# A change to a kernel

A Trainium2 kernel in Tile. Each change is traced through the code before it is run; then its result is given, and at the end why.

## The inputs

From the reference program:

~~~python
D_MODEL = 1024
BATCH = 1
SEQ = 256
DEPTH = 2
HEAD_DIM = 64
N_HEADS_MIX = 4
W_MIX = N_HEADS_MIX * HEAD_DIM
N_MIXERS = 4
QBLK = 128
ROPE_THETA = 500000.0
ROPE_DIMS = HEAD_DIM // 4
EPS = 1e-6
NEG = -1e30
BIG = 1e30
NSA_CMP_LEN = 32
NSA_CMP_STRIDE = 16
NSA_CMP_HIDDEN = 2 * HEAD_DIM
NSA_SEL_LEN = 64
NSA_TOPN = 16
NSA_WINDOW = 512
DIL_CONFIGS = ((128, 1), (512, 4), (2048, 16))
FOX_BIAS_INIT = 2.0
D_FF = 2816
N_EXPERTS = 8
TOP_K = 2
N_DENSE_LAYERS = (DEPTH + 1) // 2
N_MOE_LAYERS = DEPTH // 2
IN_SIZES = (W_MIX, 6 * HEAD_DIM, 3 * N_HEADS_MIX, 3 * W_MIX, 3 * W_MIX, 3 * W_MIX, N_HEADS_MIX, N_MIXERS * D_MODEL)
IN_COLS = sum(IN_SIZES)
POS_OFFSET_MAX = 4096
kernel_name = 'hybrid_nsa_dilated_stickbreak_fox_moe'
~~~

The reference program's inputs, by name, type and shape:

~~~text
x: float32 [1, 256, 1024]
c: float32 [1, 1024]
positions: int32 [1, 256]
w_ada: float32 [2, 1024, 6144]
b_ada: float32 [2, 6144]
norm_mix: float32 [2, 1024]
norm_ffn: float32 [2, 1024]
w_in: float32 [2, 1024, 7056]
qk_gain: float32 [2, 8, 64]
nsa_pe_k: float32 [2, 32, 64]
nsa_pe_v: float32 [2, 32, 64]
nsa_ck_w1: float32 [2, 2048, 128]
nsa_ck_w2: float32 [2, 128, 64]
nsa_cv_w1: float32 [2, 2048, 128]
nsa_cv_w2: float32 [2, 128, 64]
fox_bias: float32 [2, 4]
w_branch: float32 [2, 4, 256, 1024]
w_out: float32 [2, 1024, 1024]
ffn_w1: float32 [1, 1024, 2816]
ffn_w3: float32 [1, 1024, 2816]
ffn_w2: float32 [1, 2816, 1024]
router_w: float32 [1, 1024, 8]
moe_w1: float32 [1, 8, 1024, 2816]
moe_w3: float32 [1, 8, 1024, 2816]
moe_w2: float32 [1, 8, 2816, 1024]
~~~

## The kernel

This version passes the check below. Parts that the changes do not touch are left out, as marked.

~~~python
import math
from collections import deque
from contextlib import ExitStack
import numpy as np
import concourse.bass as bass
import concourse.tile as tile
from concourse import mybir
from concourse._compat import with_exitstack
F32 = mybir.dt.float32
F32R = mybir.dt.float32r
I32 = mybir.dt.int32
U32 = mybir.dt.uint32
AF = mybir.ActivationFunctionType
OP = mybir.AluOpType
AX = mybir.AxisListType
PSUM = bass.MemoryType.PSUM
P = 128
D = 1024
S = 256
L = 2
KD = D // P
NH = 4
DH = 64
FF = 2816
# ... lines 25 to 30 stand in the diff
ADA_MIX = (((0, 2), (0, 4), (0, 3)), ((1, 4), (1, 3)))
ADA_FFN = ((1, 1), (1, 0))
STEP_MIX = (14.0, 18.0)
# ... lines 34 to 76 left out
def _consts():
# ... lines 78 to 101 left out
    put("iota", np.arange(256)[None, :])
    put("sel", (i[:, None] % 32) == np.arange(32)[None, :])
    inv = np.float32(500000.0) ** (-np.arange(0, 16, 2, dtype=np.float32) / np.float32(16))
    put("inv", inv[None, :])
    put("iota8", np.arange(8)[None, :])
    return c
class Stream:
    def __init__(self, clk, plan):
        self.clk, self.plan = clk, plan
        self.free = deque()
        self.lanes = {}
        self.loaded = {}
        self.nload = 0
        self.index = {}
        self.pieces = []
# ... lines 117 to 123 stand in the diff
        self.done = {}
        self.wring = deque()
        self.look = -1
        self.limit = {}
        self.naux = 0
    def add_slots(self, pool, names, last=None):
        for n in names:
            self.limit[n] = len(self.plan) if last is None else self.index[last]
            self.free.append((pool, n))
# ... lines 133 to 139 stand in the diff
        return self.lanes.setdefault(name, (deque(), deque()))
    def request(self, key, ap, lane="aux"):
        self.lane(lane)[0].append((key, ap))
        self.issue()
    def move(self, lane, last=None):
        free = self.lane(lane)[1]
        while free:
            self.add_slots(free[0][0], [free.popleft()[1]], last)
    def _load(self, key, ap, name, slot, free):
        t = slot[0].tile([P, CH], F32, name=name, tag=slot[1])
# ... lines 150 to 153 left out
        if self.plan[-1][0] == key:
# ... lines 155 to 159 left out
    def issue(self):
# ... lines 161 to 165 left out
        while self.nload < len(self.plan):
# ... lines 167 to 172 left out
            key, ap = self.plan[self.nload]
            self._load(key, ap, f"raw{self.nload}", self.free.popleft(), self.free)
            self.nload += 1
    def _release(self, key):
        _, _, slot, free = self.loaded.pop(key)
        free.append(slot)
        self.issue()
    def ensure(self, upto):
        while self.nsplit < min(upto, len(self.pieces)):
            key, h = self.pieces[self.nsplit]
            if key not in self.loaded:
# ... lines 184 to 196 stand in the diff
            self.done[self.nsplit] = (wh[:, :hn], wl[:, :hn])
            if h == 1:
                self._release(key)
            self.nsplit += 1
    def presplit(self, key, n=2):
        self.ensure(self.at[(key, 0)] + n)
    def half(self, key, h):
        p = self.at[(key, h)]
        self.ensure(p + 1)
        return self.done.pop(p)
    def halves(self, key):
        p = self.at[(key, 0)]
        for h in range(2):
            self.ensure(p + h + 1 + self.look)
            yield self.done.pop(p + h)
# ... lines 212 to 217 left out
    def raw(self, key):
        t, n = self.loaded[key][:2]
        return t[:, :n]
    def raw_done(self, key):
        self._release(key)
class Clock:
# ... lines 224 to 228 left out
        self.bufs = {}
        self.last = 0.0
# ... lines 231 to 233 left out
    def box(ap):
# ... lines 235 to 237 left out
        lo = hi = ap.offset % row if row > 1 else 0
        for st, n in q[1:]:
# ... lines 240 to 244 left out
    def tile(self, ap):
        n = ap.name
        if n not in self.tiles:
            acc = {}
            t = ap.tensor
            tag = getattr(t, "tag", None)
            if tag is not None:
                h = self.bufs.setdefault(tag, [])
                k = t.tag_meta.bufs
                if len(h) >= k:
                    acc[(0, P, 0, 1 << 30, None, True)] = max(self.tiles[h[-k]].values(), default=0.0)
                h.append(n)
            self.tiles[n] = acc
        return self.tiles[n]
# ... lines 259 to 275 left out
    def note(self, eng, op, outs, ins, tiled):
# ... lines 277 to 283 left out
        if op == "dma_start":
            self.t[eng] = start + 0.05
            if eng == "sy":
                self.bus = max(self.bus, start + 1.3) + outs[0].nbytes() / 360e3
                end = self.bus + 1.9
            else:
                end = start + 4.0
        else:
            end = self.t[eng] = start + self.cost(eng, op, outs[0], ins, tiled)
# ... lines 293 to 298 left out
        self.last = max(self.last, end)
# ... lines 300 to 317 left out
                self.clk.note(self.name, op, o, i, "tile_position" in kw)
            return r
        return call
class Weave:
# ... lines 322 to 327 left out
    def add(self, gen, first=False):
        self.threads.insert(0 if first else len(self.threads), [gen, 0.0, None])
# ... lines 330 to 332 left out
    def _step(self, th, force=False):
        gen, ready, wait = th
        t = self.clk.t
        if wait is not None and wait != "sync":
# ... lines 337 to 348 left out
        th[2] = None
        self.clk.last = 0.0
# ... lines 351 to 355 left out
        th[1] = max(th[1], self.clk.last + 0.1)
# ... lines 357 to 380 left out
        self.back = set()
# ... lines 382 to 392 left out
        while self.tail in self.back:
# ... lines 394 to 396 left out
def trunk(ctx, tc, A):
    nc = tc.nc
    clk = Clock(nc)
    pe, dv, sc, gp, sy = clk.pe, clk.dv, clk.sc, clk.gp, clk.sy
    ctx.enter_context(tc.manual_schedule())
    cpool = ctx.enter_context(tc.tile_pool(name="cpool", bufs=1))
    rpool = ctx.enter_context(tc.tile_pool(name="rpool", bufs=1))
    wpool = ctx.enter_context(tc.tile_pool(name="wpool", bufs=1))
    sm = ctx.enter_context(tc.tile_pool(name="sm", bufs=2))
    mb = ctx.enter_context(tc.tile_pool(name="mixb", bufs=1))
    psx = ctx.enter_context(tc.tile_pool(name="psx", bufs=3, space=PSUM))
    psm = ctx.enter_context(tc.tile_pool(name="psm", bufs=2, space=PSUM))
    pst = ctx.enter_context(tc.tile_pool(name="pst", bufs=2, space=PSUM))
    psa = ctx.enter_context(tc.tile_pool(name="psa", bufs=1, space=PSUM))
    def bank(pool, name, tag):
        return pool.tile([P, 512], F32, name=name, tag=tag)
    px = lambda name: bank(psx, name, "x")
    pm = lambda name: bank(psm, name, "m")
    pt = lambda name: bank(pst, name, "t")
    wv = Weave(clk)
    wv.bank = (pt("t0").tensor.tag, 2)
    pa = lambda name: bank(psa, name, "a")
    def acc_banks(name):
        return [px(f"{name}{b}") for b in range(3)] + [pa(f"{name}3")]
    plan = []
    def ko(w):
        return w.rearrange("(k p) n -> p k n", p=P)
    def add(key, ap):
        plan.append((key, ap))
    def ada_ap(key):
        _, l, s, j = key
# ... lines 428 to 461 left out
    ffn_items = with_lag([(("w1", 0, j), ("w3", 0, j)) for j in range(NF)], [("w2", 0, j) for j in range(NF)])
    pairs = [(e, j) for e in range(NE) for j in range(NF)]
    moe_items = with_lag([(("e13", e, j, 0), ("e13", e, j, 1)) for e, j in pairs], [("e2", e, j) for e, j in pairs])
    order = []
    for l in range(L):
        order += [("in", l, j) for j in range(12)] + mixf[l] + [("wo", l, j) for j in range(4)]
        order += ffn_items if l == 0 else moe_items
# ... lines 469 to 475 stand in the diff
    xT = cpool.tile([P, KD, S], F32, name="xT")
    bada = cpool.tile([P, L, 48], F32, name="bada")
    nrm = cpool.tile([P, 2, L, KD], F32, name="nrm")
# ... lines 479 to 481 left out
    posi = kp.tile([P, 2], I32, name="posi")
# ... lines 483 to 491 left out
    bp = bc.enter_context(tc.tile_pool(name="begin", bufs=1))
# ... lines 493 to 496 left out
        for s_ in (1, 0):
# ... lines 498 to 510 left out
    ident = C("ident")
    idr = cpool.tile([P, P], F32R, name="idr")
    def rsqrt(y, t, a):
        dv.tensor_scalar(t.bitcast(I32), a.bitcast(I32), 1, None, op0=OP.logical_shift_right)
        dv.tensor_scalar(y.bitcast(I32), t.bitcast(I32), -1.0, float(0x5F3759DF), op0=OP.mult, op1=OP.add)
        for _ in range(3):
# ... lines 517 to 519 left out
    def mm3(out, ah, al, bh, bl, start, stop):
        pe.matmul(out, ah, bh, start=start, stop=False)
        pe.matmul(out, ah, bl, start=False, stop=False)
        pe.matmul(out, al, bh, start=False, stop=stop)
    cact = cpool.tile([P, KD], F32, name="cact")
    sc.activation(cact, cT, AF.Tanh, scale=0.5)
    dv.scalar_tensor_tensor(cact, cact, 1.0, cT, op0=OP.add, op1=OP.mult)
    dv.tensor_scalar(cact, cact, 0.5, None, op0=OP.mult)
# ... lines 528 to 542 left out
    for s_ in range(2):
# ... lines 544 to 551 left out
    def ada_cols(q, fill=lambda: warm(WARM[0])):
        ps = pa(f"ada0{q}")
# ... lines 554 to 564 left out
        ps = pt(f"adas{q}")
# ... lines 566 to 602 left out
    class Gap:
# ... lines 604 to 609 left out
        def fill(self, n=1):
            for _ in range(n):
                if self.j == 0:
                    self.ps = px(f"adag{self.l}{self.s}")
                key = ("ada", self.l, self.s, self.j)
                w = st.raw(key).rearrange("p (k n) -> p k n", k=2)
                for k in range(2):
                    ada_mm(self.ps[:, 0:256], w[:, k], 2 * self.j + k, self.j == 0 and k == 0, self.j == 3 and k == 1)
                st.raw_done(key)
                self.j += 1
        def end(self):
            yield "sync"
            while self.j < 4:
                yield self.fill()
                yield "sync"
            row = sm.tile([P, 512], F32, name=f"adarow{self.l}{self.s}", tag="sq", bufs=3)[:, 0:256]
            dv.tensor_copy(row, self.ps[:, 0:256])
            yield "sync"
            ada_mod(self.l, self.s, row)
    def rope_tables():
# ... lines 630 to 634 left out
        kk = bp.tile([P, 2, 8], F32, name="kk")
        big = 12582912.0
        dv.tensor_scalar(kk, ang, 1.0 / (2 * math.pi), big, op0=OP.mult, op1=OP.add)
        dv.tensor_scalar(kk, kk, -big, None, op0=OP.add)
        rest = 2 * math.pi
        for bits in (6, 15, 24, None):
            cpart = np.float32(rest if bits is None else math.floor(rest * 2 ** bits) / 2 ** bits)
            rest -= float(cpart)
            dv.scalar_tensor_tensor(ang, kk, -float(cpart), ang, op0=OP.mult, op1=OP.add)
        lim = 3.1415925
        r2 = bp.tile([P, 2, 8], F32, name="r2")
        dv.tensor_scalar(kk, ang, math.pi / 2, None, op0=OP.is_gt)
        dv.tensor_scalar(r2, ang, math.pi / 2, None, op0=OP.add)
        dv.scalar_tensor_tensor(r2, kk, -2 * math.pi, r2, op0=OP.mult, op1=OP.add)
        dv.tensor_scalar(ang, ang, lim, -lim, op0=OP.min, op1=OP.max)
# ... lines 650 to 657 stand in the diff
            self.sq = []
        def feed(self, dp):
            sq = sm.tile([P, 512], F32, name=f"sq{self.tag}{dp}", tag="sq", bufs=3)
            sc.activation(sq, xT[:, 2 * dp:2 * dp + 2, :].rearrange("p a t -> p (a t)"), AF.Square)
            if dp == 1:
                gp.tensor_tensor(self.sq[0], self.sq[0], sq, op=OP.add)
            else:
                self.sq.append(sq)
            if dp == 3:
                self.ps = pm(f"nps{self.tag}")
                for n, sq in enumerate(self.sq):
                    for a in range(2):
                        for i in range(2):
                            pe.matmul(self.ps[:, i:i + 1], sq[:, a * S + i * P:a * S + (i + 1) * P], C("ones", 0, 1),
                                      start=(n + a + i == 0), stop=(n + a + i == 4))
        def feed_all(self):
            sq = [sm.tile([P, 512], F32, name=f"sq{self.tag}{n}", tag="sq", bufs=3) for n in range(3)]
# ... lines 675 to 685 left out
        def stats(self, fill=lambda: None):
# ... lines 687 to 705 left out
        def tiles(self, ds, l, which, each=None):
# ... lines 707 to 713 left out
            def first(d):
                if d % 2 == 0:
                    self.u2 = sm.tile([P, 512], F32, name=f"u{self.tag}{d}", tag="sq", bufs=3)
# ... lines 717 to 734 left out
        def finish(self, l, which, each=None):
            self.tiles(range(KD), l, which, each)
    def feat_part(ps, w, h, ks):
        wh, wl = (v.rearrange("p (k n) -> p k n", k=4) for v in w)
        for k in ks:
            for t in range(2):
                kk = h * 4 + k
                mm3(ps[:, t * S:(t + 1) * S], wh[:, k, t * P:(t + 1) * P], wl[:, k, t * P:(t + 1) * P],
                    hh[:, kk, :], hl[:, kk, :], start=(kk == 0 and t == 0), stop=(kk == KD - 1 and t == 1))
    def tok_part(ps, w, h, ks, n=256):
        wh, wl = (v.rearrange("p (k n) -> p k n", k=4) for v in w)
        for i in range(2):
            for k in ks:
                kk = h * 4 + k
# ... lines 749 to 760 left out
    def acc_chunk(key, ps4, xh, xl, first, then=None, mid=None):
# ... lines 762 to 778 left out
    def mixer(l, mb, mp, pre):
# ... lines 780 to 789 left out
        merged = mb.tile([P, KD, S], F32, name="merged")
# ... lines 791 to 799 left out
        def evac_tok(ps, c0, n):
            v = ps.rearrange("p (i n) -> p i n", i=2)
            a, b = c0, c0 + n
            if a < NQK:
                e = min(b, NQK)
                sc.activation(qk[:, :, a:e], v[:, :, 0:e - a], AF.Copy)
                sq = mp.tile([P, 2, 256], F32, name="qsq", tag="t2k", bufs=2)
# ... lines 807 to 894 left out
                Pm = mp.tile([P, 1552], F32, name="P" + name, tag="Pm", bufs=2)
# ... lines 896 to 939 left out
            Pm = mp.tile([P, 1552], F32, name="P" + name, tag="Pm", bufs=2)
# ... lines 941 to 991 left out
        def pv(mi, name, parts, extra=None):
# ... lines 993 to 1014 left out
            oh = mb.tile([P, 512], F32R, name="oh" + name, tag="oh", bufs=2)
# ... lines 1016 to 1039 left out
        def compress_hidden(kv):
# ... lines 1041 to 1043 left out
            for r in range(4):
                for g in range(4):
                    j = 4 * r + g
                    pe.matmul(ps[32 * g:32 * (g + 1), 0:P], blk[:, j, :], w[:, j, :], start=(r == 0), stop=(r == 3),
                              tile_position=(0, 32 * g))
# ... lines 1049 to 1263 left out
        half = {}
# ... lines 1265 to 1290 left out
        for it in mixf[l]:
# ... lines 1292 to 1298 left out
            else:
                mi = it[2]
                wv.until(lambda: mi in oT)
                oh, ol, kt = oT.pop(mi)
# ... lines 1303 to 1337 left out
        mh = mb.tile([P, 512], F32R, name=f"mh{l}{j}", tag="oh", bufs=2)
        ml = mb.tile([P, 512], F32R, name=f"ml{l}{j}", tag="ol", bufs=2)
        mv = merged[:, 2 * j:2 * j + 2, :].rearrange("p a t -> p (a t)")
        sc.activation(mh, mv, AF.Copy, scale=0.5)
        dv.scalar_tensor_tensor(ml, mv, 0.5, mh.bitcast(F32), op0=OP.mult, op1=OP.subtract)
# ... lines 1343 to 1352 left out
    def ffn(fp, norm_next, gap):
        banks = acc_banks("f2")
        acts = {}
        wv.add(ada_thread(ADA_FFN, STEP_FFN), True)
        def up(j):
# ... lines 1358 to 1372 left out
        def down(j):
            ah, al = acts.pop(j)
            last = j == NF - 1
            if last:
                wv.until(lambda: not wv.threads)
            acc_chunk(("w2", 0, j), banks, [ah[:, 0:S], ah[:, S:512]], [al[:, 0:S], al[:, S:512]], j == 0,
                      residual(banks, mod[(0, 5)], norm_next, gap) if last else None)
        for j in range(NF):
            up(j)
            if j:
                down(j - 1)
        down(NF - 1)
    def moe(fp, nf, gap, consts):
        ohs = sm.tile([P, D], F32R, name="ohs", tag="adarow", bufs=1)
        ohv = ohs[:, 0:512].rearrange("p (a e s) -> p a e s", a=2, e=2)
        cste, rw = consts
        us, iota = cste[:, 0:P], cste[:, P:]
        rwh = fp.tile([P, KD, NE], F32R, name="rwh")
# ... lines 1391 to 1403 stand in the diff
        flips = {}
        def flip(d):
            for (i, n), ps in flips.items():
                pe.matmul(ps[:, d % 4 * P:(d % 4 + 1) * P], (hh, hl)[n][:, d, i * P:(i + 1) * P], idr, start=True,
                          stop=True)
        def flipped(b):
            for (i, n), ps in flips.items():
                sc.activation((th, tl)[n][:, i, b * 512:(b + 1) * 512], ps, AF.Copy)
        def each(d):
            if d == 0:
                for i, n, bank_ in ((0, 0, px), (0, 1, px), (1, 0, pa), (1, 1, pt)):
                    flips[(i, n)] = bank_(f"tt{i}{n}")
            mm3(rl[0:NE, 0:S], rwh[:, d, :], rwl[:, d, :], hh[:, d, :], hl[:, d, :], start=(d == 0), stop=(d == KD - 1))
            if d < 4:
                flip(d)
        nf.finish(1, 1, each)
        flipped(0)
        lgT = sm.tile([P, 512], F32, name="lgT", tag="sq", bufs=3)[0:NE, 0:S]
        dv.tensor_copy(lgT, rl[0:NE, 0:S])
        lg = pm("lg")
        for i in range(2):
# ... lines 1425 to 1430 stand in the diff
        i8 = fp.tile([P, 2, 8], U32, name="i8")
        f8 = fp.tile([P, 2, 8], F32, name="f8")
        for i in range(2):
# ... lines 1434 to 1437 left out
        m1 = fp.tile([P, 2, NE], F32, name="m1")
        m2 = fp.tile([P, 2, NE], F32, name="m2")
        msk = fp.tile([P, 2, NE], F32, name="msk")
        gat = fp.tile([P, 2, NE], F32, name="gat")
        pos = fp.tile([P, 2, NE], F32, name="pos")
        w = fp.tile([P, 2, 2], F32, name="gw")
        io = iota[:, S:S + NE][:, None, :].to_broadcast([P, 2, NE])
        for c, mk in enumerate((m1, m2)):
            dv.tensor_tensor(mk, io, f8[:, :, c:c + 1].to_broadcast([P, 2, NE]), op=OP.is_equal)
        dv.tensor_tensor(msk, m1, m2, op=OP.add)
        ps = pm("pos")
        pe.matmul(ps[:, 0:8], us, msk[:, 0], start=True, stop=True)
# ... lines 1450 to 1465 stand in the diff
            dv.reciprocal(w[:, :, 0:1], w[:, :, 0:1])
            dv.tensor_tensor(w[:, :, 1:2], w[:, :, 1:2], w[:, :, 0:1], op=OP.mult)
            for i in range(2):
                dv.tensor_scalar(m1[:, i], m1[:, i], w[:, i, 0:1], None, op0=OP.mult)
                dv.scalar_tensor_tensor(gat[:, i], m2[:, i], w[:, i, 1:2], m1[:, i], op0=OP.mult, op1=OP.add)
# ... lines 1471 to 1509 stand in the diff
                yh = mb.tile([P, 512], F32R, name=f"yh{tag}{n}", tag="oh", bufs=2)
                yl = mb.tile([P, 512], F32R, name=f"yl{tag}{n}", tag="ol", bufs=2)
                sc.activation(yh, banks[n], AF.Copy, scale=gs[:, 0:1])
# ... lines 1513 to 1527 stand in the diff
                            sc.activation(t2[:, t * S:(t + 1) * S], ps[:, t * S:(t + 1) * S], AF.Copy,
                                          scale=mod[(1, 5)][:, 2 * b + t:2 * b + t + 1])
                        o = xT[:, 2 * b:2 * b + 2, :].rearrange("p a t -> p (a t)")
                        dv.tensor_tensor(o, o, t2, op=OP.add)
                    else:
                        for t in range(2):
                            d = 2 * b + t
                            dv.scalar_tensor_tensor(xT[:, d, :], ps[:, t * S:(t + 1) * S], mod[(1, 5)][:, d:d + 1],
# ... lines 1536 to 1610 stand in the diff
            for e in range(NE):
# ... lines 1612 to 1618 stand in the diff
                for b in range(2):
                    ps = pt(f"gx{e}{b}")
                    for j in range(4):
                        d = b * 4 + j
                        for n, (src, i) in enumerate([(s_, i_) for s_ in (th, tl) for i_ in range(2)]):
                            pe.matmul(ps[:, j * P:(j + 1) * P], src[:, i, d * P:(d + 1) * P], ohv[:, i, e % 2],
                                      start=(n == 0), stop=(n == 3))
                    dv.tensor_copy(Xx[:, b * 4:(b + 1) * 4, :].rearrange("p a s -> p (a s)"), ps)
                yb = [px(f"xy{e}{n}") for n in range(2)]
                for j in range(NF):
                    ws = []
                    for c in range(2):
                        wt = rpool.tile([P, CH], F32, name=f"xw13{e}_{j}{c}", tag=f"r{c}")
                        sy.dma_start(wt, A["moe_w13"][0, e, j, c])
                        ws.append(wt.rearrange("p (k n) -> p k n", k=4))
                    w2t = fp.tile([P, CH], F32, name=f"xw2{e}_{j}", tag="f11")
                    sy.dma_start(w2t.rearrange("p (k n) -> p k n", k=2), ko(A["moe_w2"][0, e, j * 256:(j + 1) * 256]))
                    for t in range(2):
# ... lines 1637 to 1643 stand in the diff
                        a = s
                        sc.activation(s[:, 0:P], ps[:, 0:P], AF.Silu)
                        dv.tensor_tensor(s[:, 0:P], s[:, 0:P], ps[:, P:2 * P], op=OP.mult)
                        for n in range(2):
                            pe.matmul(yb[n], a[:, 0:P], w2t[:, t * 1024 + n * 512:t * 1024 + (n + 1) * 512],
                                      start=(j == 0 and t == 0), stop=(j == NF - 1 and t == 1))
                yy = scale_y(yb, gs, f"x{e}")
                for f in scatter_steps(yy, ohT, f"x{e}", True):
# ... lines 1652 to 1659 left out
        ps = {n: px(n) for n in ("pcq", "pck", "pt0")}
# ... lines 1661 to 1702 left out
    for l in range(L):
        nf = Norm(f"f{l}")
        with ExitStack() as mc:
            mp = mc.enter_context(tc.tile_pool(name=f"mix{l}", bufs=1, reuse_waits="tile"))
            merged, half = mixer(l, mb, mp, pre if l == 0 else {})
        if l == 1:
            kc.close()
        with ExitStack() as fc:
            fp = fc.enter_context(tc.tile_pool(name=f"ffn{l}", bufs=1, reuse_waits="tile"))
            last = ("w2", 0, NF - 1) if l == 0 else None
            st.add_slots(fp, [f"f{l}{i}" for i in range(NX[l])], last)
            st.add_halves(fp, [f"f{l}{i}" for i in range(NWX[l])], last)
            st.lane("gap")[1].extend((fp, f"g{l}{i}") for i in range(4))
            if l == 1:
                consts = [fp.tile([P, NCST - NCST2], F32, name="cste"), fp.tile([P, KD, NE], F32, name="rw")]
                sy.dma_start(consts[0], A["cst"][:, NCST2:])
                sy.dma_start(consts[1], A["router_w"])
            g1 = Gap(2 * l)
# ... lines 1721 to 1731 stand in the diff
                n2 = Norm("m1")
                g2 = Gap(1)
                g2.load()
                ffn(fp, n2, g2)
                dbg("dbg_ffn0")
                st.presplit(("in", 1, 0))
                n2.stats(lambda: g2.fill(FILL[1][1]))
                g2.fill(FILL[1][2])
                st.lane("gap")[1].clear()
                n2.finish(1, 0)
                wv.add(g2.end(), True)
            else:
                moe(fp, nf, g1, consts)
def host_arrays(inputs):
# ... lines 1746 to 1759 left out
    a["b_ada"] = np.ascontiguousarray(f["b_ada"].reshape(L, 48, P).transpose(2, 0, 1))
    a["norms"] = np.stack([f[n].reshape(L, KD, P).transpose(2, 0, 1) for n in ("norm_mix", "norm_ffn")], axis=1)
# ... lines 1762 to 1764 left out
    full = np.concatenate([w[:, :, :t0], w[:, :, nt:]], axis=2)
    a["w_in"] = cols(full, full.shape[2] // 256)
    tail = w[:, :, t0:nt].reshape(L, KD, P, nt - t0).transpose(0, 2, 1, 3)
    a["w_in_tail"] = np.ascontiguousarray(tail).reshape(L, P, KD * (nt - t0))
    a["qk_gain"] = f["qk_gain"]
    kv = lambda n: np.stack([f[n.format(c)] for c in "kv"], axis=1)
    a["nsa_pe"] = kv("nsa_pe_{}").reshape(L, 2, 16, 2, DH).transpose(3, 4, 0, 1, 2).reshape(P, L, 2, 16)
    a["nsa_w2"] = kv("nsa_c{}_w2").transpose(2, 0, 1, 3)
    for n in ("nsa_ck_w1", "nsa_cv_w1", "fox_bias", "w_branch", "w_out", "ffn_w2", "moe_w2"):
# ... lines 1774 to 1781 stand in the diff
def kernel(**inputs):
    import concourse.bacc as _bacc
    from concourse.bass_utils import run_bass_kernel_spmd as _run
# ... lines 1785 to 1790 left out
    aps["out"] = nc.dram_tensor("out_0", (P, KD, S), F32, kind="ExternalOutput").ap()
# ... lines 1792 to 1794 left out
    o = np.asarray(r.results[0]["out_0"])
    return np.ascontiguousarray(o.transpose(1, 0, 2).reshape(D, S).T).reshape(1, S, D)
~~~

## The check

Each version is built for the chip and then run in the instruction-level simulator with its race detector on. The run must end, and the outputs must be finite and agree with the reference within bounds. A version can fail by a data race, a semaphore race, a deadlock, NaN or inf, wrong values, a read of memory that it has not written, or a refusal by the build. The simulator fills memory that was never written with NaN and refuses most reads of bytes that still belong to an earlier tile. Tile gives a tile its slot at its first write; tiles of one tag take their slots in the order in which the code first writes them, while other ready work may be reordered; a deadlock over slots is found when the kernel is built.

## Change 1, to the kernel above

~~~diff
--- before.py
+++ after.py
@@ -25,6 +25,8 @@
 NF = FF // 256
 NE = 8
 SLOTS = 128
+BASE, MORE = 64, 32
+RAW = ("e13", "e2")
 NEG = -1e30
 EPS = 1e-6
 CH = 2048
@@ -117,7 +119,8 @@
         for ci, (key, ap) in enumerate(plan):
             assert key not in self.index, key
             self.index[key] = ci
-            self.pieces += [(key, 0), (key, 1)]
+            if key[0] not in RAW:
+                self.pieces += [(key, 0), (key, 1)]
         self.pieces[1:3] = self.pieces[2:0:-1]
         self.at = {p: i for i, p in enumerate(self.pieces)}
         self.nsplit = 0
@@ -133,7 +136,7 @@
         self.issue()
     def add_halves(self, pool, names, last=None):
         for n in names:
-            self.limit["wh" + n] = len(self.plan) if last is None else self.index[last]
+            self.limit["w" + n] = len(self.plan) if last is None else self.index[last]
             self.wring.appendleft((pool, n))
             self.look += 1
     def lane(self, name):
@@ -184,13 +187,13 @@
                 break
             t, n = self.loaded[key][:2]
             hn = n // 2
-            while self.limit["wh" + self.wring[0][1]] < self.index[key]:
+            while self.limit["w" + self.wring[0][1]] < self.index[key]:
                 self.wring.popleft()
                 self.look -= 1
             pool, tag = self.wring[0]
             self.wring.rotate(-1)
-            wh = pool.tile([P, CH // 2], F32R, name=f"wh{self.nsplit}", tag="wh" + tag)
-            wl = pool.tile([P, CH // 2], F32R, name=f"wl{self.nsplit}", tag="wl" + tag)
+            w = pool.tile([P, CH], F32R, name=f"w{self.nsplit}", tag="w" + tag)
+            wh, wl = w[:, :CH // 2], w[:, CH // 2:]
             src = t[:, h * hn:(h + 1) * hn]
             self.clk.sc.activation(wh[:, :hn], src, AF.Copy)
             self.clk.dv.tensor_tensor(wl[:, :hn], src, wh[:, :hn].bitcast(F32), op=OP.subtract)
@@ -469,7 +472,7 @@
     for it in order:
         add_item(it)
     st = Stream(clk, plan)
-    NSLOT, NWH, NWX, NX = 3, 4, (0, 0), (4, 5)
+    NSLOT, NWH, NWX, NX = 3, 4, (0, 0), (4, 4)
     st.add_halves(wpool, [str(i) for i in range(NWH)])
     cst = cpool.tile([P, NCST0], F32, name="cst")
     cT = cpool.tile([P, KD], F32, name="cT")
@@ -650,8 +653,8 @@
         dv.tensor_scalar(r2, r2, lim, -lim, op0=OP.min, op1=OP.max)
         sc.activation(sin, ang, AF.Sin)
         sc.activation(cos, r2, AF.Sin)
-    hh = cpool.tile([P, KD, S], F32R, name="hh")
-    hl = cpool.tile([P, KD, S], F32R, name="hl")
+    hh = cpool.tile([P, KD, S], F32R, name="hh", tag="hh")
+    hl = cpool.tile([P, KD, S], F32R, name="hl", tag="hl")
     class Norm:
         def __init__(self, tag):
             self.tag = tag
@@ -1391,13 +1394,12 @@
         rwl = fp.tile([P, KD, NE], F32R, name="rwl")
         sc.activation(rwh, rw, AF.Copy)
         dv.tensor_tensor(rwl, rw, rwh.bitcast(F32), op=OP.subtract)
-        xe = mb.tile([P, 2, KD, SLOTS], F32R, name="xe", tag="merged")
-        half = lambda e: 0 if e % 2 == 0 else 1 + e // 2 % 2
         def X(e):
-            if half(e) == 2:
-                return xe[:, 0], xe[:, 1]
-            c = slice(half(e) * SLOTS, (half(e) + 1) * SLOTS)
-            return hh[:, :, c], hl[:, :, c]
+            if e not in xs:
+                n = "hh" if e // 2 % 2 == 0 else "hl"
+                xs[e] = xs[e + 1] = cpool.tile([P, KD, S], F32, name=f"x{e}", tag=n)
+            return xs[e][:, :, e % 2 * SLOTS:(e % 2 + 1) * SLOTS]
+        xs = {}
         th = fp.tile([P, 2, D], F32R, name="th")
         tl = fp.tile([P, 2, D], F32R, name="tl")
         rl = pm("rl")
@@ -1425,6 +1427,8 @@
             pe.transpose(lg[:, i * 8:(i + 1) * 8], lgT[:, i * P:(i + 1) * P], C("ident", 0, NE)[0:NE, :])
         st.move("gap")
         st.move("aux")
+        st.add_slots(wpool, [f"w{i}" for i in range(NWH)])
+        st.add_slots(mb, ["merged"])
         for d in range(4, KD):
             flip(d)
         t8 = fp.tile([P, 2, 8], F32, name="t8")
@@ -1450,16 +1454,17 @@
         pe.matmul(ps[:, 8:16], C("ones"), msk[:, 0], start=True, stop=False)
         pe.matmul(ps[:, 8:16], us, msk[:, 1], start=False, stop=True)
         dv.tensor_scalar(pos, msk, -1000.0, 1000.0, op0=OP.mult, op1=OP.add)
-        st.presplit(("e13", 0, 0, 1), 2)
         flipped(1)
         dv.tensor_tensor(pos, pos, ps[:, 0:16].rearrange("p (i e) -> p i e", i=2), op=OP.add)
         cnt = fp.tile([P, 2], F32, name="cnt")
         cnti = fp.tile([P, 1], I32, name="cnti")
+        cnte = fp.tile([P, NE], I32, name="cnte")
         def gates():
             for i in range(2):
                 pe.matmul(ps[:, 16:24], C("ones"), msk[:, i], start=i == 0, stop=i == 1)
             dv.tensor_reduce(cnt[:, 0:1], ps[:, 16:24], axis=AX.X, op=OP.max)
             dv.tensor_copy(cnti, cnt[:, 0:1])
+            dv.tensor_copy(cnte, ps[:, 16:24])
             dv.tensor_tensor(w[:, :, 1:2], t8[:, :, 1:2], t8[:, :, 0:1], op=OP.subtract)
             sc.activation(w[:, :, 1:2], w[:, :, 1:2], AF.Exp)
             dv.tensor_scalar(w[:, :, 0:1], w[:, :, 1:2], 1.0, None, op0=OP.add)
@@ -1471,39 +1476,55 @@
         def onehot(e, off):
             dv.tensor_tensor(ohv, iota[:, off:off + SLOTS][:, None, None, :].to_broadcast([P, 2, 2, SLOTS]),
                              pos[:, :, e:e + 2][:, :, :, None].to_broadcast([P, 2, 2, SLOTS]), op=OP.is_equal)
-        def flip_oh(e, tag, res):
+        def columns(e, tag, lo, n):
+            o = fp.tile([P, 2, P], F32R, name=f"oc{tag}", tag="oc")
+            dv.tensor_tensor(o.rearrange("p i (c n) -> p i c n", n=n),
+                             iota[:, lo:lo + n][:, None, None, :].to_broadcast([P, 2, P // n, n]),
+                             pos[:, :, e:e + 1][:, :, :, None].to_broadcast([P, 2, P // n, n]), op=OP.is_equal)
+            return o
+        def flip_oh(e, tag, res, lo=0, n=BASE):
             def f():
+                oh = columns(e, f"{tag}{e}", lo, n)
                 ps = pt(f"rt{tag}{e}")
                 for i in range(2):
-                    pe.matmul(ps[:, i * P:(i + 1) * P], ohv[:, i, e % 2], idr, start=True, stop=True)
+                    pe.matmul(ps[:, i * P:(i + 1) * P], oh[:, i], idr, start=True, stop=True)
                 for i in range(2):
-                    pe.matmul(ps[:, S:S + 1], ohv[:, i, e % 2].bitcast(F32), gat[:, i, e:e + 1], start=(i == 0),
-                              stop=(i == 1))
-                ohT = ohs[:, 512 + e % 2 * S:512 + (e % 2 + 1) * S]
+                    pe.matmul(ps[:, S:S + 1], oh[:, i].bitcast(F32), gat[:, i, e:e + 1], start=(i == 0), stop=(i == 1))
+                ohT = ohs[:, 512:512 + S]
                 gs = fp.tile([P, 1], F32, name=f"gs{tag}{e}", tag="gs", bufs=2)
                 sc.activation(ohT, ps[:, 0:S], AF.Copy)
                 dv.tensor_copy(gs, ps[:, S:S + 1])
                 res["ohT"], res["gs"] = ohT, gs
             return f
+        def flip_more(e, res):
+            def f():
+                res["gso"] = fp.tile([P, 2], F32, name=f"gso{e}", tag="gso", bufs=2)
+                res["oho"] = fp.tile([P, 2, S], F32, name=f"oho{e}", tag="oho")
+                for r in range(2):
+                    oh = columns(e, f"o{r}{e}", BASE + r * MORE, MORE)
+                    ps = pt(f"ro{r}{e}")
+                    for i in range(2):
+                        pe.matmul(ps[:, i * P:(i + 1) * P], oh[:, i], idr, start=True, stop=True)
+                    for i in range(2):
+                        pe.matmul(ps[:, S:S + 1], oh[:, i].bitcast(F32), gat[:, i, e:e + 1], start=(i == 0),
+                                  stop=(i == 1))
+                    sc.activation(res["oho"][:, r], ps[:, 0:S], AF.Copy)
+                    dv.tensor_copy(res["gso"][:, r:r + 1], ps[:, S:S + 1])
+            return f
         def gather(e):
-            def pick(b, n):
+            def pick(b):
                 def f():
-                    first = e == 0
-                    ps = (px if first and n else pt)(f"g{e}{b}{n}")
+                    ps = pt(f"xg{e}{b}")
                     for t in range(2):
                         d = 2 * b + t
-                        for i in range(2):
-                            pe.matmul(ps[:, t * S:(t + 1) * S], (th, tl)[n][:, i, d * P:(d + 1) * P],
-                                      ohv[:, i].rearrange("p e s -> p (e s)"), start=(i == 0), stop=(i == 1))
+                        for n, (src, i) in enumerate([(s_, i_) for s_ in (th, tl) for i_ in range(2)]):
+                            pe.matmul(ps[:, t * S:(t + 1) * S], src[:, i, d * P:(d + 1) * P],
+                                      ohv[:, i].rearrange("p e s -> p (e s)"), start=(n == 0), stop=(n == 3))
                     v = ps.rearrange("p (t e s) -> p t e s", t=2, e=2)
-                    for k in range(2):
-                        o = X(e + k)[n][:, 2 * b:2 * b + 2, :]
-                        if first and n:
-                            dv.tensor_copy(o, v[:, :, k])
-                        else:
-                            sc.activation(o, v[:, :, k], AF.Copy)
+                    sc.activation(X(e)[:, 2 * b:2 * b + 2, :], v[:, :, 0], AF.Copy)
+                    dv.tensor_copy(X(e + 1)[:, 2 * b:2 * b + 2, :], v[:, :, 1])
                 return f
-            return [pick(b, n) for b in range(4) for n in range(2)]
+            return [pick(b) for b in range(4)]
         def scale_y(banks, gs, tag):
             out = []
             for n in range(2):
@@ -1513,15 +1534,26 @@
                 dv.scalar_tensor_tensor(yl, banks[n], gs[:, 0:1], yh.bitcast(F32), op0=OP.mult, op1=OP.subtract)
                 out.append((yh, yl))
             return out
-        def scatter_steps(yy, ohT, tag, final=None):
+        def scatter_steps(yy, ohT, tag, final=None, rest=None):
             def part(b):
                 def f():
                     ps = pt(f"sc{tag}{b}")
                     yh, yl = yy[b // 2]
-                    for t in range(2):
-                        o = ((2 * b + t) % 4) * P
-                        pe.matmul(ps[:, t * S:(t + 1) * S], yh[:, o:o + P], ohT, start=True, stop=False)
-                        pe.matmul(ps[:, t * S:(t + 1) * S], yl[:, o:o + P], ohT, start=False, stop=True)
+                    def base(n):
+                        for t in range(2):
+                            o = ((2 * b + t) % 4) * P
+                            pe.matmul(ps[:, t * S:(t + 1) * S], (yh, yl)[n][:, o:o + P], ohT, start=(n + t == 0),
+                                      stop=(n + t == 2))
+                    base(0)
+                    if rest is not None:
+                        reg, yo, oho = rest
+                        q = slice(MORE * b, MORE * (b + 1))
+                        def add(r):
+                            for t in range(2):
+                                pe.matmul(ps[:, t * S:(t + 1) * S], yo[q, r * S + t * P:r * S + (t + 1) * P],
+                                          oho[q, r, :], start=False, stop=False, tile_position=(MORE * b, 0))
+                        arms(reg, add)
+                    base(1)
                     if final is None:
                         t2 = sm.tile([P, 512], F32, name=f"sa{tag}{b}", tag="sq", bufs=3)
                         for t in range(2):
@@ -1536,75 +1568,158 @@
                                                     xT[:, d, :], op0=OP.mult, op1=OP.add)
                 return f
             return [part(b) for b in range(4)]
-        state = {0: {}, 1: {}}
+        def arms(reg, work, back=False):
+            with tc.If(reg > BASE):
+                if not back:
+                    work(0)
+                with tc.If(reg > BASE + MORE):
+                    work(1)
+                if back:
+                    work(0)
+        state = {0: {}}
         onehot(0, 0)
         for f in gather(0):
             f()
         gates()
-        side = deque([lambda: (gap.fill(4 - gap.j), st.move("gap")), flip_oh(0, "m", state[0]), lambda: deque(gap.end(), 0), flip_oh(1, "m", state[1])])
+        side = deque([lambda: (gap.fill(4 - gap.j), st.move("gap")), flip_oh(0, "m", state[0]),
+                      lambda: deque(gap.end(), 0), flip_more(0, state[0])])
         more = deque()
-        ybanks, acts, atT = {}, {}, {}
+        regs, ybanks, yobank, acts, atT, actso, atTo = {}, {}, {}, {}, {}, {}, {}
+        blocks = [tuple(range(j, min(j + 2, NF))) for j in range(0, NF, 2)]
+        def raw13(e, j, kk):
+            return st.raw(("e13", e, j, kk // 4)).rearrange("p (k t n) -> p k t n", k=4, t=2)[:, kk % 4]
+        def raw2(e, j):
+            return st.raw(("e2", e, j)).rearrange("p (t n) -> p t n", t=2)
         def up_half(e, j, c, ps):
-            Xh, Xl = X(e)
-            for h, (wh, wl) in enumerate(st.halves(("e13", e, j, c))):
-                whv = wh.rearrange("p (k n) -> p k n", k=2)
-                wlv = wl.rearrange("p (k n) -> p k n", k=2)
-                for k in range(2):
-                    kk = 4 * c + 2 * h + k
-                    mm3(ps, Xh[:, kk, :], Xl[:, kk, :], whv[:, k, :], wlv[:, k, :],
-                        start=(kk == 0), stop=(kk == KD - 1))
+            x = X(e)
+            for kk in range(4 * c, 4 * c + 4):
+                w = raw13(e, j, kk)
+                for t in range(2):
+                    pe.matmul(ps[t * BASE:(t + 1) * BASE, 0:S], x[:, kk, 0:BASE], w[:, t], start=(kk == 0),
+                              stop=(kk == KD - 1), tile_position=(0, t * BASE))
         def flip_act(e, j):
-            a = acts.pop((e, j))
             p2 = pt(f"at{e}_{j}")
-            for t in range(2):
-                pe.transpose(p2[:, t * P:(t + 1) * P], a[:, t * P:(t + 1) * P], ident)
-            at = sm.tile([P, 512], F32R, name=f"ath{e}_{j}", tag="sq", bufs=3)
-            ath, atl = at[:, 0:256], at[:, 256:512]
-            sc.activation(ath, p2[:, 0:256], AF.Copy)
-            dv.tensor_tensor(atl, p2[:, 0:256], ath.bitcast(F32), op=OP.subtract)
-            atT[(e, j)] = (ath, atl)
+            pe.transpose(p2[:, 0:P], acts.pop((e, j)), ident)
+            at = atT[(e, j)] = fp.tile([P, P], F32, name=f"at{e}_{j}", tag="at", bufs=2)
+            sc.activation(at, p2[:, 0:P], AF.Copy)
         def down(e, j):
             if j == 0:
                 ybanks[e] = [px(f"y{e}_{n}") for n in range(2)]
-            ath, atl = atT.pop((e, j))
-            for h, (wh, wl) in enumerate(st.halves(("e2", e, j))):
-                for n in range(2):
-                    mm3(ybanks[e][n], ath[:, h * P:(h + 1) * P], atl[:, h * P:(h + 1) * P],
-                        wh[:, n * 512:(n + 1) * 512], wl[:, n * 512:(n + 1) * 512],
-                        start=(j == 0 and h == 0), stop=(j == NF - 1 and h == 1))
+            at, w = atT.pop((e, j)), raw2(e, j)
+            for n in range(2):
+                for t in range(2):
+                    pe.matmul(ybanks[e][n][t * BASE:(t + 1) * BASE, :], at[:, t * BASE:(t + 1) * BASE],
+                              w[:, t, n * 512:(n + 1) * 512], start=(j == 0), stop=(j == NF - 1),
+                              tile_position=(0, t * BASE))
+        def up_more(e, b, ps):
+            x = X(e)
+            def work(r):
+                lo = BASE + r * MORE
+                for kk in range(KD):
+                    for p, j in enumerate(blocks[b]):
+                        w = raw13(e, j, kk)
+                        for t in range(2):
+                            g = MORE * (2 * p + t)
+                            pe.matmul(ps[g:g + MORE, r * S:(r + 1) * S], x[:, kk, lo:lo + MORE], w[:, t],
+                                      start=(kk == 0), stop=(kk == KD - 1), tile_position=(0, g))
+            return work
+        def down_more(e, b):
+            at, yo = atTo.pop((e, b)), yobank[e]
+            def work(r):
+                for p, j in enumerate(blocks[b]):
+                    w = raw2(e, j)
+                    for t in range(2):
+                        k = MORE * (2 * p + t)
+                        for q in range(4):
+                            pe.matmul(yo[MORE * q:MORE * (q + 1), r * S:(r + 1) * S], at[:, r, k:k + MORE],
+                                      w[:, t, q * S:(q + 1) * S], start=(b == 0 and k == 0 and r == 0),
+                                      stop=(b == len(blocks) - 1 and k == MORE and r == 0),
+                                      tile_position=(0, MORE * q))
+            return work
+        def act_more(e, b, ps):
+            v = ps.rearrange("p (r n) -> p r n", r=2)
+            s = sm.tile([P, 512], F32, name=f"so{e}_{b}", tag="sq", bufs=3)[:, 0:S].rearrange("p (r n) -> p r n", r=2)
+            sc.activation(s, v[:, :, 0:P], AF.Silu)
+            dv.tensor_tensor(s, s, v[:, :, P:S], op=OP.mult)
+            actso[(e, b)] = s
+        def flip_more_act(e, b):
+            a = actso.pop((e, b))
+            p2 = pt(f"ao{e}_{b}")
+            for r in range(2):
+                pe.transpose(p2[:, r * P:(r + 1) * P], a[:, r], ident)
+            at = atTo[(e, b)] = fp.tile([P, 2, P], F32, name=f"ato{e}_{b}", tag="ato", bufs=2)
+            sc.activation(at, p2[:, 0:S].rearrange("p (r n) -> p r n", r=2), AF.Copy)
+        def done2(e, b):
+            for j in blocks[b]:
+                st.raw_done(("e2", e, j))
+        def finish(e):
+            yy = scale_y(ybanks.pop(e), state[e]["gs"], f"m{e}")
+            yo, src, gso = fp.tile([P, 512], F32, name=f"yo{e}", tag="yo"), yobank.pop(e), state[e]["gso"]
+            for r in range(2):
+                sc.activation(yo[:, r * S:(r + 1) * S], src[:, r * S:(r + 1) * S], AF.Copy, scale=gso[:, r:r + 1])
+            r = state.pop(e)
+            return scatter_steps(yy, r["ohT"], f"m{e}", e == NE - 1 or None, (regs[e], yo, r["oho"]))
         for i, (e, j) in enumerate(pairs):
+            if j == 0:
+                regs[e] = nc.values_load(cnte[0:1, e:e + 1], engines=(mybir.EngineType.PE,), min_val=0, max_val=S)
             if j == 0 and e % 2 and e + 1 < NE:
                 more.append(lambda e=e: onehot(e + 1, 0))
                 more.extend(gather(e + 1))
+            b, last = j // 2, j in (blocks[j // 2][-1],)
+            if last:
+                pso = pm(f"uvo{e}_{b}")
+                dv.memset(pso, 0.0)
+            if j == 1:
+                yobank[e] = pa(f"yo{e}")
+                dv.memset(yobank[e], 0.0)
             ps = pm(f"uv{e}_{j}")
             up_half(e, j, 0, ps)
             if i:
                 flip_act(*pairs[i - 1])
+                if j % 2 == 0:
+                    flip_more_act(*((e, b - 1) if j else (e - 1, len(blocks) - 1)))
             up_half(e, j, 1, ps)
-            s = sm.tile([P, 512], F32, name=f"es{e}_{j}", tag="sq", bufs=3)[:, 0:256]
-            sc.activation(s, ps[:, 0:256], AF.Silu)
-            dv.tensor_tensor(s, s, ps[:, 256:512], op=OP.mult)
+            s = sm.tile([P, 512], F32, name=f"es{e}_{j}", tag="sq", bufs=3)[:, 0:P]
+            sc.activation(s, ps[:, 0:P], AF.Silu)
+            dv.tensor_tensor(s, s, ps[:, P:S], op=OP.mult)
             acts[(e, j)] = s
             if side:
                 side.popleft()()
+            if last:
+                ups = up_more(e, b, pso)
+                downs = down_more(e, b - 1) if b else None
+                def work(r):
+                    ups(r)
+                    if downs is not None:
+                        downs(r)
+                arms(regs[e], work)
+                act_more(e, b, pso)
+                for jj in blocks[b]:
+                    for c in range(2):
+                        st.raw_done(("e13", e, jj, c))
             if i:
                 e2, j2 = pairs[i - 1]
                 down(e2, j2)
+                if last and b:
+                    done2(e, b - 1)
                 if j2 == NF - 1:
-                    yy = scale_y(ybanks.pop(e2), state[e2]["gs"], f"m{e2}")
+                    arms(regs[e2], down_more(e2, len(blocks) - 1), True)
+                    done2(e2, len(blocks) - 1)
                     side.append(lambda: None)
-                    side.extend(scatter_steps(yy, state.pop(e2)["ohT"], f"m{e2}"))
-                    if e2 + 2 < NE:
-                        state[e2 + 2] = {}
-                        side.append(flip_oh(e2 + 2, "m", state[e2 + 2]))
+                    side.extend(finish(e2))
+                    state[e] = {}
+                    side.append(flip_oh(e, "m", state[e]))
+                    side.append(flip_more(e, state[e]))
             if more:
                 more.popleft()()
         e = NE - 1
         assert not side and not more
         flip_act(e, NF - 1)
+        flip_more_act(e, len(blocks) - 1)
         down(e, NF - 1)
-        yy = scale_y(ybanks.pop(e), state[e]["gs"], f"m{e}")
-        for f in scatter_steps(yy, state[e]["ohT"], f"m{e}", True):
+        arms(regs[e], down_more(e, len(blocks) - 1), True)
+        done2(e, len(blocks) - 1)
+        for f in finish(e):
             f()
         mxv = nc.values_load(cnti[0:1, 0:1], min_val=0, max_val=S)
         with tc.If(mxv > SLOTS):
@@ -1612,7 +1727,7 @@
                 if e % 2 == 0:
                     onehot(e, SLOTS)
                 r = {}
-                flip_oh(e, "x", r)()
+                flip_oh(e, "x", r, SLOTS, SLOTS)()
                 ohT, gs = r["ohT"], r["gs"]
                 Xx = fp.tile([P, CH], F32, name=f"Xx{e}", tag="f10")[:, 0:KD * SLOTS]
                 Xx = Xx.rearrange("p (k s) -> p k s", k=KD)
@@ -1637,7 +1752,7 @@
                         ps = pt(f"xu{e}_{j}{t}")
                         for wi in range(2):
                             for k in range(KD):
-                                o = wi * 256 + t * P
+                                o = t * 256 + wi * P
                                 pe.matmul(ps[:, wi * P:(wi + 1) * P], ws[k // 4][:, k % 4, o:o + P], Xx[:, k, :],
                                           start=(k == 0), stop=(k == KD - 1))
                         s = sm.tile([P, 512], F32, name=f"xs{e}_{j}{t}", tag="sq", bufs=3)
@@ -1721,11 +1836,10 @@
             g1.load()
             out_proj(l, merged, half, nf, g1)
             dbg(f"dbg_mix{l}")
-            st.presplit(("w1", 0, 0) if l == 0 else ("e13", 0, 0, 0))
+            if l == 0:
+                st.presplit(("w1", 0, 0))
             nf.stats(lambda: g1.fill(FILL[2 * l][1]))
             g1.fill(FILL[2 * l][2])
-            if l == 1:
-                st.presplit(("e13", 0, 0, 1), 1)
             if l == 0:
                 nf.finish(l, 1)
                 wv.add(g1.end(), True)
@@ -1774,8 +1888,8 @@
         a[n] = f[n]
     a["ffn_w1"] = cols(f["ffn_w1"], NF)
     a["ffn_w3"] = cols(f["ffn_w3"], NF)
-    up = np.stack([f[n].reshape(1, NE, 2, 4, P, NF, 256) for n in ("moe_w1", "moe_w3")], axis=6)
-    a["moe_w13"] = up.transpose(0, 1, 5, 2, 4, 3, 6, 7).reshape(1, NE, NF, 2, P, CH)
+    up = np.stack([f[n].reshape(1, NE, 2, 4, P, NF, 2, P) for n in ("moe_w1", "moe_w3")], axis=7)
+    a["moe_w13"] = up.transpose(0, 1, 5, 2, 4, 3, 6, 7, 8).reshape(1, NE, NF, 2, P, CH)
     a["router_w"] = np.ascontiguousarray(f["router_w"][0].reshape(KD, P, NE).transpose(1, 0, 2))
     a["cst"] = _consts()
     return {k: np.ascontiguousarray(v) for k, v in a.items()}
~~~

### Trace

1. Hunks in order.
- Constants `BASE, MORE = 64, 32`; `RAW` keys get no split pieces.
- `Stream`: `wh` and `wl` become halves of one `[P, CH]` tile, tag `"w"+tag`.
- `NX` (4,5) becomes (4,4); `hh`, `hl` get explicit tags.
- `X(e)`: fp32 tiles in `cpool` on tags `hh`/`hl`.
- Raw slots added: `w0..w3` in `wpool`, `merged` in `mb`.
- `cnte` (I32 counts); MoE presplits removed.
- `columns`, `flip_oh`, `flip_more`: tags `oc`, `gso`, `oho`, `pt` banks.
- `gather`: four matmuls per group, evacuated by `sc` and `dv`.
- `scatter_steps`: `base(0)`, conditional row-tiled `add`, `base(1)`.
- Main loop: fp32 column-tiled matmuls, `arms`, `pso` (`pm`), `yobank` (`pa`), `values_load` for PE only.
- Overflow path: `flip_oh(..., SLOTS, SLOTS)`, new offset `o`.
- Host: `moe_w13` relaid out.

2. Layout. The transposed array has axes (e, j, c, p, k, t, w, n), with 4·2·2·128 = 2048 = CH. `raw13[:, t]` is 256 columns, w1 then w3, so Silu on `0:P` times `P:S` matches. The overflow offset `t*256 + wi*P` fits a k block of 512 columns.

3. `up_half`. `x[:, kk, 0:64]` is the stationary operand, with output at partitions t·64 and `tile_position=(0, t*64)`. Each t has `start` at kk=0. The Trainium skill, "PSUM — Partial Sum Buffer", states that `first_mm` clears bits per bank and written quadrant, so t=1 leaves quadrants 0-1 alone. `s` is [(t,slot), n]; transposed it is [n, (t,slot)], which `down` slices as `at[:, t*64:(t+1)*64]`. The y banks hold [(t,slot), 512]. `columns` with n=64 repeats the one-hot twice, so `ohT` and `gs` have rows (c,slot) and the scatter sums both t halves.

4. Overflow up-projection. NF = 11, blocks (0,1)…(8,9),(10,). g = 0, 32, 64, 96; the last block uses 0, 32 only. Does r=1's `start` damage r=0? It clears bits after r=0's eight kk steps are complete, and data stays. Unwritten rows and skipped arms hold the zeros of `dv.memset(pso, 0.0)`; Silu(0)·0 = 0.

5. `down_more` flags. `start` occurs only at b=0, k=0, r=0, once per quadrant q, issued at j=3. r=1 has no start; r=0's start cleared its bits, so its first matmul overwrites and later ones add. r=1 is nested inside r=0's condition, so the clear always precedes it. For b=5, `back=True` runs r=1 first and r=0's k=32 carries `stop`. With skipped arms, `yo` copies the memset zeros from j=1 times `gso`, finite.

6. Scatter flags. `base(0)`: t=0 starts and clears the bank, t=1 overwrites columns 256:512. `add` and `base(1)` accumulate, `stop` at n=1, t=1. `yo[q]` holds d in 256b..256b+255, which is blocks 2b+t, and `oho` repeats 32 slots four times, so rows 32b hold the needed copy. `yo` and `oho` are both F32.

7. Row tile in the scatter bank. Can `add` (row tile 32b, K=32) collide with `base`? The same page warns that TensorE writes from different row tiles of one tiling mode into one bank collide. All `add` matmuls of one `ps` use the same row tile `(MORE*b, 0)`, and each b takes its own `pt` tile. `base` spans all 128 rows, so it is not a second row tile of that mode, and `add` sits in an `If` block scheduled as a unit. For a full-array write beside a row-tiled one the Trainium skill does not say more; this is a residual risk.

8. `gather`: do `sc.activation(..., v[:, :, 0])` and `dv.tensor_copy(..., v[:, :, 1])` collide on one bank? Two readers on one bank do collide, but both access tile `ps`, and Tile serializes same-bank pairs of two engines within a tensor. The same holds for `oho`/`gso` out of `ro`.

9. X tiles. x0 takes tag `hh` (bufs=1). The last `hh` readers are `flip(4..7)`, issued on PE before `gather(0)`. x2 (e//2=1) takes `hl`, x4 takes `hh`: gathered at e=3, after the last x0 reader, `up_more(1,5)`. x6 is gathered at e=5, after x2's readers at e=3. No writer waits on a later reader. Size is 8 KiB in each case.

10. `pm` ring (2 slots). Order: uv0, uvo(1), uv1, uv2, uvo(3), uv3. uvo(1) takes the slot of `pos`, read by `gates()` earlier. uv1 takes uv0's slot, read at j=0. uv2 takes uv1's, read at j=1 before `act_more`. j=9: uvo, uv9; j=10: uvo reuses uv9's, uv10 reuses uvo(9)'s, read by `act_more` at j=9. Every release precedes the writer in code.

11. `sq` ring (3 slots). j=1: es1, so0. j=2: `flip_act` and `flip_more_act` read both, then es2. With a scatter step: es, sa, so, and `sa` is consumed at once. At e=0, j=2: so0, es2, adarow; es3 takes so0's slot, already read. The lines of `ada_mod` are left out.

12. `ato` (2 slots): ato(b) is written at j=2b+2 and read at j=2b+3. ato4 is written and read at j=10, `flip_more_act` coming before `down_more(e,4)`. ato5 is written and read at (e+1,0). `atTo.pop` always finds its key.

13. `px` and `pa`. `ybanks[0]` is created at i=1, after `gap.fill` has taken one `px` slot: three in all. At (e,1), `down(e,0)` writes y banks after `scale_y` in `finish(e-1)` at (e,0). `yobank[e]` is memset at j=1, after `finish(e-1)` read the previous one at j=0.

14. Side queue. Filled at (e,0) with 7 items: none at j=1, scatters j=2-5, `flip_oh(e)` j=6, `flip_more(e)` j=7. `ohT` and `oho` are overwritten only after the four scatters, and `state[e]` is complete before `finish(e)`. `more` has 5 items at odd e. Both are empty at the end. `gate` values `gat` precede `flip_oh(0)`.

15. Stream slots. Slots: r0-2, four `f1i`, four `w`, `merged`, plus moved aux and gap slots: at least 12, 16 with gap. Peak at odd j=3: e13 for j=2,3 (4 chunks), e2 for j=0,1 (2), plus e2(2): 7. At (e,0): e13 2, e2(e-1,10) 1. The plan order with lag is left out, and 7 plus a small lag fits. The `w` slots are free: no pieces remain after `wo`. `merged` is last read by `out_proj`. Tags `f10`, `f11` still exist with NX=4. All slots are 8 KiB.

16. Arms. `regs[e]` is loaded for PE only, and every arm holds only matmuls. `cnte` is written by `gates()` before the first load. Count 65-96 uses r=0, 97-128 r=1, and above 128 the overflow path; slots 0-127 are each covered once. Raw tiles read in arms are released after them (`raw_done`, `done2`).

17. SBUF. Added: oc 1 KiB, oho 2, at 1, ato 2, yo 2, about 8 KiB; one 8 KiB `f` slot is removed. Net near zero. F32R tiles `oc` are written by `dv` and read by matmuls with `idr`, F32R on both sides; fp32 matmuls pair F32 with F32.

18. Weighing. No printed line gives a certain fault. The riskiest new access is the row-tiled `add` into the scatter bank; `tile_position=(MORE * b, 0)` with one `pt` tile per b closes it against other row tiles. Possible below that: a refusal over PE-only `If` blocks or space, and slot order in omitted lines. The forecast is a pass.

Verdict before the run: it passes the check (chance of passing: 57 in 100).

### Result

The version passed the check.

## Why change 1 passed

A near version read memory that it had not written, or went out of bounds:

~~~text
RuntimeError: Attempt to read data for psum tensor uvo0_0_8802 (id: 279) accessed memory that's potentially conflicting with
  - br33_8155 (line 415, id: 256)
  - uv0_0_8748 (line 415, id: 275)
~~~

From that version to this one (the hunks that bear on the fault; 6 others are left out):

~~~diff
--- before.py
+++ after.py
@@ -1616,11 +1622,8 @@
                             g = MORE * (2 * p + t)
                             pe.matmul(ps[g:g + MORE, r * S:(r + 1) * S], x[:, kk, lo:lo + MORE], w[:, t],
-                                      start=(kk == 0 and r == 0), stop=(kk == KD - 1), tile_position=(0, g))
+                                      start=(kk == 0), stop=(kk == KD - 1), tile_position=(0, g))
             return work
         def down_more(e, b):
-            at = atTo.pop((e, b))
-            if b == 0:
-                yobank[e] = pa(f"yo{e}")
-            yo = yobank[e]
+            at, yo = atTo.pop((e, b)), yobank[e]
             def work(r):
                 for p, j in enumerate(blocks[b]):
@@ -1663,4 +1667,10 @@
                 more.extend(gather(e + 1))
             b, last = j // 2, j in (blocks[j // 2][-1],)
+            if last:
+                pso = pm(f"uvo{e}_{b}")
+                dv.memset(pso, 0.0)
+            if j == 1:
+                yobank[e] = pa(f"yo{e}")
+                dv.memset(yobank[e], 0.0)
             ps = pm(f"uv{e}_{j}")
             up_half(e, j, 0, ps)
@@ -1677,5 +1687,4 @@
                 side.popleft()()
             if last:
-                pso = pm(f"uvo{e}_{b}")
                 ups = up_more(e, b, pso)
                 downs = down_more(e, b - 1) if b else None
~~~

The weakest place is the pair of PSUM tiles whose only matmul writers sit inside `arms`, while their readers stand outside it. `act_more` reads both r halves of `pso` on all partitions for every expert. `up_more` writes half r only when `reg > BASE` or `reg > BASE + MORE`, and for block (10,) only g = 0 and 32, partitions 0-63.

`dv.memset(pso, 0.0)` writes the whole tile under its own name first, so skipped parts give Silu(0)·0 = 0. `dv.memset(yobank[e], 0.0)` at j == 1 does the same for the copy in `finish`.

The near version had `pso = pm(f"uvo{e}_{b}")` with no memset. Its message names a read of `uvo0_0` over bytes still held by `uv0_0` and `br33`. The reader is likely the Silu in `act_more`, with at least one arm skipped for expert 0. The rule comes from the check's statement and the message: most reads of bytes that belong to an earlier tile are refused.

On the chip (not run), the Trainium skill, "PSUM — Partial Sum Buffer", states that unwritten bytes keep their old data. In the printed code a skipped arm also skips its `down_more` and its `add`, so its stale half would not be read further than `atTo` or `yo`. For block (10,) only columns 0-63 of `at` are read; whether `pe.transpose` would carry an inf or NaN from the other rows into them is not settled here. The near run stopped at `uvo0_0`, so a `yobank` failure is not run.

The trace in hindsight. Step 4 decided it: "Unwritten rows and skipped arms hold the zeros of `dv.memset(pso, 0.0)`", with step 5 covering `yobank`. Step 18 ranked the row-tiled `add` riskiest; the near run points at `pso` instead.

Step 15 is false in "Peak at odd j=3 … 7": `down(e2, j2)` reads e2(2) after the `raw_done` of the four e13 chunks, so the code needs 6 chunks at once. The conclusion stands.

Steps 11 and 15 rested on left-out lines (`ada_mod`, plan order); step 17's space sum was rough. The pass settles the PE-only `If` blocks, space and slot order. Step 7's row-tile doubt stays open for the chip.

To carry over. When a change moves a tile's writers under a runtime `If` and leaves a reader outside it, check that an unconditional write covers every byte the reader touches, for the skipped-arm case and for short last blocks.
